# A change to a kernel

A Trainium2 kernel in raw Bass. Each change is traced through the code before it is run; then its result is given, and at the end why.

## The inputs

From the reference program:

~~~python
D_MODEL = 1024
BATCH = 1
SEQ = 256
DEPTH = 1
SC_WIDTH = D_MODEL
CONV_K = 3
GMLP_WIDTH = D_MODEL
GMLP_GROUPS = 8
GMLP_GROUP_DIM = GMLP_WIDTH // GMLP_GROUPS
CHUNK = 128
N_EXPERTS = 32
TOP_K = 4
D_FF = D_MODEL
SWIGLU_LIMIT = 7.0
SWIGLU_ALPHA = 1.702
MOE_BLOCK = 256
NORM_EPS = 1e-6
D_IN = 3 * SC_WIDTH + 2 * GMLP_WIDTH + 2 * D_MODEL
kernel_name = "hybrid_conv_gmlp_moe_adaln_trunk"
_drawn_inputs = setup_inputs
def setup_inputs(seed: int = 0) -> dict:
    key = jax.random.key(seed)
    ks = jax.random.split(key, 19)
    def nrm(k, shape, std):
        return jax.random.normal(k, shape, jnp.float32) * std
    return {
        "x": nrm(ks[0], (BATCH, SEQ, D_MODEL), 1.0),
        "c": nrm(ks[1], (BATCH, D_MODEL), 1.0),
        "w_ada": nrm(ks[2], (DEPTH, D_MODEL, 6 * D_MODEL), 0.5 * D_MODEL ** -0.5),
        "b_ada": nrm(ks[3], (DEPTH, 6 * D_MODEL), 0.1),
        "norm_mix_g": 1.0 + nrm(ks[4], (DEPTH, D_MODEL), 0.05),
        "w_in": nrm(ks[5], (DEPTH, D_MODEL, D_IN), D_MODEL ** -0.5),
        "conv_w": nrm(ks[6], (DEPTH, CONV_K, SC_WIDTH), CONV_K ** -0.5),
        "w_spatial": nrm(ks[7], (DEPTH, GMLP_GROUPS, CHUNK, CHUNK), CHUNK ** -0.5),
        "b_spatial": 1.0 + nrm(ks[8], (DEPTH, GMLP_GROUPS, CHUNK), 0.1),
        "ln_v_g": 1.0 + nrm(ks[9], (DEPTH, GMLP_WIDTH), 0.05),
        "w_out": nrm(ks[10], (DEPTH, D_MODEL, D_MODEL), D_MODEL ** -0.5),
        "norm_ffn_g": 1.0 + nrm(ks[11], (DEPTH, D_MODEL), 0.05),
        "router_w": nrm(ks[12], (DEPTH, D_MODEL, N_EXPERTS), D_MODEL ** -0.5),
        "router_b": nrm(ks[13], (DEPTH, N_EXPERTS), 0.01),
        "w_gate_up": nrm(ks[14], (DEPTH, N_EXPERTS, D_MODEL, 2 * D_FF), D_MODEL ** -0.5),
        "b_gate_up": nrm(ks[15], (DEPTH, N_EXPERTS, 2 * D_FF), 0.02),
        "w_down": nrm(ks[16], (DEPTH, N_EXPERTS, D_FF, D_MODEL), D_FF ** -0.5),
        "b_down": nrm(ks[17], (DEPTH, N_EXPERTS, D_MODEL), 0.02),
        "final_norm_g": 1.0 + nrm(ks[18], (D_MODEL,), 0.05),
    }
def setup_inputs(seed=0):
    import zlib
    import numpy as np
    out = dict(_drawn_inputs(seed))
    spreads = {}
    factors = {'b_spatial': 3.601, 'ln_v_g': 6.097, 'router_b': 11.754, 'b_gate_up': 8.0, 'b_down': 8.0}
    for name, (base, spread) in spreads.items():
        noise = np.random.default_rng([zlib.crc32(name.encode()), seed]).standard_normal(out[name].shape)
        drawn = base * np.exp(spread * noise) if base else spread * noise
        out[name] = __import__('jax').numpy.asarray(drawn.astype(out[name].dtype))
    for name, factor in factors.items():
        out[name] = (out[name] * factor).astype(out[name].dtype)
    return out
~~~

## The kernel

This version passes the check below. Parts that the changes do not touch are left out, as marked.

~~~python
import concourse.bass as bass
from concourse import mybir
from contextlib import ExitStack
def hybrid_trunk(nc, x_in, c_in, w_ada, b_ada, norm_mix_g, w_in, conv_w, w_spatial, b_spatial, ln_v_g,
                 w_out, norm_ffn_g, router_w, router_b, w_gate_up, b_gate_up, w_down, b_down,
                 final_norm_g, out):
    f32r = mybir.dt.float32r
    f32, i32, u32, bf16 = mybir.dt.float32, mybir.dt.int32, mybir.dt.uint32, mybir.dt.bfloat16
    ALU, ACT, AX = mybir.AluOpType, mybir.ActivationFunctionType, mybir.AxisListType
    ds = bass.ds
    P = 128
    DEPTH, D, D_IN = w_in.shape
    T = x_in.shape[1]
    E = router_w.shape[2]
    FF = w_down.shape[2]
    NG = w_spatial.shape[1]
    TOP_K = 4
    LIMIT, ALPHA, EPS = 7.0, 1.702, 1e-6
    TA = T // P
    KT = D // P
    HALF = 512
    NH = D // HALF
    CAP = 32
    MAXR = T // CAP
    NQ = P // CAP
    QC = D // NQ
    KQ = QC // P
    ALL_ROUNDS = T * TOP_K // CAP + E
# ... lines 29 to 55 left out
    with ctx:
        def sb(name, shape, dt=f32):
            return ctx.enter_context(nc.sbuf_tensor(name, shape, dt))
        def sem(name):
            return ctx.enter_context(nc.semaphore(name))
# ... lines 61 to 79 left out
        HV = sb("HV", [P, TA, D])
        mod = sb("mod", [P, 3, HALF])
        EW = sb("EW", [P, 3 * HALF])
        b_gu = sb("b_gu", [P, HALF])
        ident = sb("ident", [P, P])
        iota = sb("iota", [P, CAP])
        pos = sb("pos", [P, TA, E])
        wts = sb("wts", [P, TA, E])
        cols = sb("cols", [P, 7 * KT])
        stat = sb("stat", [P, 64])
# ... lines 90 to 111 left out
        hf = tmp[:, D:3 * D].rearrange("p (k t) -> p k t", t=T)
        rows = EW[0:7 * KT, HALF:HALF + P]
        row_sum = stat[:, 58:59]
        gffn = EW[0:64, 2 * HALF:3 * HALF]
        gffn_all = EW[:, 2 * HALF:3 * HALF]
        gate = [sig, stmp]
        b_dn = EW[:, 0:HALF]
        part = EW[:, 2 * HALF:2 * HALF + T]
        wT = EW[:, 2 * HALF + T:2 * HALF + 2 * T]
        onehot = mod[:, 0, 0:8 * E].rearrange("p (n e) -> p n e", e=E)
        logits = mod[:, 0, 8 * E:10 * E].rearrange("p (a e) -> p a e", a=TA)
        mask = mod[:, 0, 10 * E:11 * E].bitcast(bf16).rearrange("p (a e) -> p a e", a=TA)
        top = mod[:, 0, 12 * E:12 * E + 16].rearrange("p (a j) -> p a j", a=TA)
        topi = mod[:, 0, 12 * E + 16:12 * E + 32].bitcast(u32).rearrange("p (a j) -> p a j", a=TA)
        topf = mod[:, 0, 12 * E + 32:12 * E + 48].rearrange("p (a j) -> p a j", a=TA)
        topw = mod[:, 0, 12 * E + 48:12 * E + 56].rearrange("p (a j) -> p a j", a=TA)
# ... lines 128 to 141 stand in the diff
        n_rounds = rounds[:, 0:E]
        freed = rounds[:, E:2 * E]
        total = rounds[:, 2 * E:2 * E + 1]
        expert_of = rounds[:, 3 * E:3 * E + ALL_ROUNDS + 1]
        expert_at = rounds[:, 5 * E + 1:6 * E + 1]
        UNITS = 6
        PLACE = ("spare", 2, 0, 8, 9, 1, 3, 4, 5, 6, 7, "trio")
        TURN = 2
        TURNS = (E - 2) // TURN
        USES = TURN * UNITS // SLOTS
        assert TURNS * TURN + 2 == E and USES * SLOTS == TURN * UNITS and SLOTS == EARLY + 2 == len(PLACE)
# ... lines 153 to 161 left out
        def down_row(u, k):
            return unit_pair(u)[:, k // KQ, (k % KQ) * D:(k % KQ + 1) * D]
        def paired(v):
            return v.rearrange("p (c q) -> p q c", q=KQ)
        def halves(v):
            return v.rearrange("p (q c) -> p q c", q=KQ)
        work = trio[:, 1, :]
        S = work[:, 0:256].rearrange("p (a s) -> p a s", a=TA)
        Sw = work[:, 256:512].rearrange("p (a s) -> p a s", a=TA)
        gfq = work[:, 640:640 + QC]
        sel = work[:, 896:896 + P].rearrange("p (j s) -> p j s", j=4)
        hg = work[:, 1024:1024 + QC]
        hTg = work[:, 1280:1280 + QC].rearrange("p (q s) -> p q s", q=KQ)
        actT = work[:, 1536:1536 + QC].rearrange("p (q s) -> p q s", q=KQ)
# ... lines 176 to 182 stand in the diff
        GU, Ub, Db, Xb = B[4], B[5], B[6], B[7]
        G = GU[:, 0:QC]
        ranks = B[4][:, 0:3 * E]
        s_x = sem("s_x"); s_rows = sem("s_rows"); s_bada_rest = sem("s_bada_rest"); s_first = [sem(f"s_first{c}") for c in range(PARTS)]; s_aside = [sem(f"s_aside{r}") for r in range(2)]; s_gffn = sem("s_gffn")
        s_ws = sem("s_ws"); s_bs = sem("s_bs"); s_lng = sem("s_lng"); s_rw = sem("s_rw")
        s_bgu = sem("s_bgu"); s_bdn = sem("s_bdn"); s_gfin = sem("s_gfin"); s_out = sem("s_out")
# ... lines 189 to 192 left out
        dve_step = sem("dve_step")
# ... lines 194 to 206 left out
        hh_ready = sem("hh_ready"); hl_ready = sem("hl_ready")
        mix_done = sem("mix_done"); gm_sb = sem("gm_sb")
        x2_ready = sem("x2_ready"); xs_ready = sem("xs_ready"); x2_sq = sem("x2_sq"); x2_var = sem("x2_var"); x2_std = sem("x2_std")
        fs_row = sem("fs_row"); fs_done = sem("fs_done"); fh_done = sem("fh_done")
        fhT_done = sem("fhT_done"); fhT_ready = sem("fhT_ready"); shl_done = sem("shl_done"); shl_ready = sem("shl_ready"); h2_ready = sem("h2_ready"); h2T_done = sem("h2T_done"); h2T_act = sem("h2T_act"); h2T_dve = sem("h2T_dve")
# ... lines 212 to 218 stand in the diff
        gathered = sem("gathered"); hg_ready = sem("hg_ready"); hTg_done = sem("hTg_done")
        hTg_ready = sem("hTg_ready"); gu_done = sem("gu_done"); gmin_ready = sem("gmin_ready")
        sig_ready = sem("sig_ready"); gs_ready = sem("gs_ready"); swT_done = sem("swT_done")
        swT_ready = sem("swT_ready"); clip_done = sem("clip_done")
        act_ready = sem("act_ready"); actT_done = sem("actT_done"); actT_ready = sem("actT_ready")
        down_done = sem("down_done"); released = sem("released")
        y_all = sem("y_all"); x3_sq = sem("x3_sq"); x3_var = sem("x3_var"); x3_std = sem("x3_std"); o_ready = sem("o_ready"); xg_ready = sem("xg_ready"); oa_ready = sem("oa_ready"); rst_ready = sem("rst_ready")
# ... lines 226 to 229 left out
        gu_v = w_gate_up[0].rearrange("e (g p q) n -> e g p (q n)", p=P, q=KQ)
        dn_v = w_down[0].rearrange("e (h g p q) n -> e h p g (q n)", h=2, p=P, q=KQ)
        bgu_v = b_gate_up[0].rearrange("e (s g c) -> g e s c", s=2, g=NQ)
        SS, VAR, STD, RST = 0, 4, 6, 8
        VS, NMU, VSS, VVAR, VSTD, VRST = 10, 14, 16, 18, 20, 22
        SS2, VAR2, STD2, RST2 = 24, 30, 32, 34
        SS3, VAR3, STD3, RST3 = 36, 42, 44, 46
        WARM = 49
        EPS_AT = 48
# ... lines 239 to 276 left out
        def _(sp):
            sp.dma_start(x_sb[:, :, :], x_in[0].rearrange("(a p) n -> p a n", p=P)).then_inc(s_x, 16)
            for n, (kind, s, h) in enumerate(units):
# ... lines 280 to 310 left out
                if n == split_units[3]:
                    for j in range(4):
                        sp.dma_start(mod[32 * j:32 * j + 32, 1:3, :], ba[j][1:3].partition_broadcast(32)).then_inc(s_bada_rest, 16)
                if n == split_units[5]:
# ... lines 315 to 322 left out
                    for i in range(TA * NH):
                        h_dn = i % NH
                        sp.dma_start(b_dn[E * i:E * i + E, :], b_down[0][:, h_dn * HALF:(h_dn + 1) * HALF]).then_inc(s_bdn, 16)
            def load(u, e):
# ... lines 327 to 329 left out
                else:
                    sp.dma_start(unit_pair(u), dn_v[e, j - NQ]).then_inc(s_unit[u % SLOTS], 16)
# ... lines 332 to 350 left out
            load(10, 1)
            sp.wait_ge(x_added, 1)
            load(11, 1)
            def freed_before(q):
# ... lines 355 to 369 stand in the diff
            before, e = next_expert(E - 1 - TURN, UNITS, last=True)
            u = UNITS * E - 1
            sp.wait_ge(released, before + UNITS)
            for g, s_half in enumerate((s_unit[u % SLOTS], s_last)):
                sp.dma_start(unit_pair(u)[:, g, :], dn_v[e, 1, :, g, :]).then_inc(s_half, 16)
# ... lines 375 to 384 stand in the diff
            done = [0]
            def one(ins, signal):
                ins.then_inc(pool_step, 1)
                done[0] += 1
                pool.wait_ge(pool_step, done[0])
                if signal is not None:
                    pool.nop().then_inc(signal, 1)
            G_ = nc.gpsimd
            one(G_.memset(ident[:, :], 0.0), None)
            one(G_.affine_select(out=ident[:, :], in_=ident[:, :], compare_op=ALU.not_equal, fill=1.0,
                                 base=0, pattern=[[-1, P]], channel_multiplier=1), c_ident)
            one(G_.iota(iota[:, :], pattern=[[1, CAP]], base=0, channel_multiplier=0,
                        allow_small_or_imprecise_dtypes=True), c_iota)
            one(G_.iota(pcol, pattern=[[1, 1]], base=0, channel_multiplier=1,
                        allow_small_or_imprecise_dtypes=True), c_pcol)
            one(G_.memset(stat[:, EPS_AT:EPS_AT + 1], EPS), c_eps)
            pool.wait_ge(s_ws, 16)
            one(G_.affine_select(out=ws_nat, in_=ws_nat, compare_op=ALU.is_ge, fill=0.0,
                                 base=0, pattern=[[0, NG], [-1, P]], channel_multiplier=1), ws_masked)
            one(G_.memset(below, 1.0), None)
            one(G_.affine_select(out=below, in_=below, compare_op=ALU.is_gt, fill=0.0,
                                 base=0, pattern=[[1, P]], channel_multiplier=-1), None)
            one(G_.memset(ones, 1.0), None)
            one(G_.memset(stack, 0.0), None)
            for j in range(4):
                v = stack[32 * j:32 * j + 32, :]
                one(G_.affine_select(out=v, in_=v, compare_op=ALU.not_equal, fill=1.0,
                                     base=0, pattern=[[-1, E]], channel_multiplier=1), c_late if j == 3 else None)
            pool.wait_ge(lg_done, 1)
            one(G_.memset(yw, 0.0), y_zero)
            one(G_.memset(SwT, 0.0), y_zero)
            one(G_.iota(handicap, pattern=[[-1, E]], base=0, channel_multiplier=0,
                        allow_small_or_imprecise_dtypes=True), None)
            for q in range(FIXED):
                one(G_.memset(handicap[:, q:q + 1], float(E * E * (FIXED - q))), None)
            one(G_.iota(rank_at[:, 0:FIXED], pattern=[[1, FIXED]], base=0, channel_multiplier=0,
# ... lines 421 to 429 stand in the diff
        def _(act):
            A = nc.scalar.activation
            act.dma_start(rows[4 * KT:5 * KT, :], c_in[0].rearrange("(k p) -> k p", p=P)).then_inc(s_rows, 16)
            act.dma_start(rows[0:KT, :], norm_mix_g[0].rearrange("(k p) -> k p", p=P)).then_inc(s_rows, 16)
            act.dma_start(rows[KT:4 * KT, :], conv_w[0].rearrange("j (k p) -> (j k) p", p=P)).then_inc(s_rows, 16)
            act.dma_start(rows[5 * KT:7 * KT, :], b_ada[0][0:2 * D].rearrange("(k p) -> k p", p=P)).then_inc(s_rows, 16)
            act.wait_ge(cols_ready, 1)
            A(cT, cols[:, 4 * KT:5 * KT], ACT.Silu).then_inc(silu_done, 1)
            act.wait_ge(s_x, 16)
            for a in range(TA):
                A(junk[a], x_sb[:, a, :], ACT.Square, accum_out=stat[:, SS + a:SS + a + 1]).then_inc(x_sq, 1)
            act.wait_ge(x_var, 1)
            A(stat[:, STD:STD + TA], stat[:, VAR:VAR + TA], ACT.Sqrt).then_inc(x_std, 1)
            def split_high(j, cs=None):
                n = split_units[j]
                src = raw_slot(n).rearrange("p (k n) -> p k n", k=KT)
                for c in range(pieces[j]) if cs is None else cs:
# ... lines 447 to 452 left out
                    A(part_of(wh[j % 2], c, j), part_of(src, c, j), ACT.Copy).then_inc(split_h, 1)
            for side in range(PARTS):
# ... lines 455 to 458 left out
                for k in (k0 + 2, k0 + 3):
                    A(hf[:, k, :], B[k // 2][:, T * (k % 2):T * (k % 2) + T], ACT.Identity,
                      scale=scm[:, k:k + 1], bias=shm[:, k:k + 1]).then_inc(hT_act, 1)
                act.wait_ge(hT_dve, 2 * side + 2)
                A(two_of(hh, 2 * side), two_of(hf, 2 * side), ACT.Copy).then_inc(hh_ready, 1)
                act.wait_ge(hT_act, 2 * side + 2)
                A(two_of(hh, 2 * side + 1), two_of(hf, 2 * side + 1), ACT.Copy).then_inc(hh_ready, 1)
                split_high(side, range(1, V_PIECES))
            split_high(2)
            for h in range(NH):
                for a in range(TA):
                    act.wait_ge(v_done, NH * h + a + 1)
                    A(HV[:, a, h * HALF:(h + 1) * HALF], B[4 + 2 * h + a][:, :], ACT.Gelu,
                      accum_out=stat[:, VS + 2 * a + h:VS + 2 * a + h + 1]).then_inc(v_gelu, 1)
            split_high(3)
            act.wait_ge(v_mu, 1)
            for a in range(TA):
                A(junk[a], HV[:, a, :], ACT.Square, bias=stat[:, NMU + a:NMU + a + 1],
                  accum_out=stat[:, VSS + a:VSS + a + 1]).then_inc(v_sq, 1)
            act.wait_ge(v_var, 1)
            A(stat[:, VSTD:VSTD + TA], stat[:, VVAR:VVAR + TA], ACT.Sqrt).then_inc(v_std, 1)
            def m_high(h, b):
                act.wait_ge(m_sum, 2 * h + b + 1)
                A(mh[:, 4 * h + 2 * b:4 * h + 2 * b + 2, :], accB[:, 2 * b:2 * b + 2, :], ACT.Copy).then_inc(mh_ready, 1)
            for h in range(NH):
                for n, s in enumerate(SECTIONS):
                    for b in range(2):
# ... lines 486 to 494 left out
                        if s == SC_C:
                            if h > 0:
                                act.wait_ge(m_sum, 2 * (h - 1) + b + 1)
                            A(accA[:, 2 * b:2 * b + 2, :], bank.rearrange("p (t n) -> p t n", n=T), ACT.Copy).then_inc(sec_act, 1)
                        elif s == U_:
                            if h > 0:
                                act.wait_ge(m_sum, 2 * (h - 1) + b + 1)
                            A(accC[:, 2 * b:2 * b + 2, :], bank.rearrange("p (t n) -> p t n", n=T), ACT.Gelu).then_inc(sec_act, 1)
                        else:
# ... lines 504 to 509 left out
                            A(sig, bank, ACT.Sigmoid).then_inc(sec_act, 1)
# ... lines 511 to 513 left out
            for h in range(NH):
                for q in range(4):
                    A(gate[h][32 * q:32 * q + 32, :], mod[32 * h:32 * h + 32, 1, :], ACT.Copy).then_inc(gm_sb, 1)
            A(stat[:, WARM:WARM + 1], stat[:, VVAR:VVAR + 1], ACT.Sqrt).then_inc(act_step, 1)
            for n in range(TA * NH):
                act.wait_ge(x2_ready, n + 1)
                a, h = n % TA, n // TA
                A(gffn_all, x_sb[:, a, h * HALF:(h + 1) * HALF], ACT.Square,
                  accum_out=stat[:, SS2 + 2 * a + h:SS2 + 2 * a + h + 1]).then_inc(x2_sq, 1)
                act.wait_ge(x2_sq, n + 1)
                if n == TA - 1:
                    for a2 in range(TA):
                        act.wait_ge(h2T_done, a2 + 1)
                        A(hT[:, 0:QW, a2 * P:(a2 + 1) * P], B[a2][:, :].rearrange("p (k t) -> p k t", t=P), ACT.Copy).then_inc(h2T_act, 1)
            act.wait_ge(x2_var, 1)
            A(stat[:, STD2:STD2 + TA], stat[:, VAR2:VAR2 + TA], ACT.Sqrt).then_inc(x2_std, 1)
            act.wait_ge(h2T_done, 4)
            A(hT[:, QW:KT, P:T], B[3][:, :].rearrange("p (k t) -> p k t", t=P), ACT.Copy).then_inc(h2T_act, 1)
            act.wait_ge(part_done, 1)
            A(part, B[6][:, 0:T], ACT.Copy).then_inc(part_ready, 1)
            act.wait_ge(top_ready, 1)
            for a in range(TA):
                A(topw[:, a, :], top[:, a, 0:TOP_K], ACT.Exp, bias=negm[:, a:a + 1],
                  accum_out=esum[:, a:a + 1]).then_inc(exp_done, 1)
            act.wait_ge(gathered, 1)
            A(halves(hg), paired(Db[:, 0:QC]), ACT.Copy).then_inc(hg_ready, 1)
            act.wait_ge(wT_done, 1)
            A(wT, B[7][:, 0:T], ACT.Copy).then_inc(wT_ready, 1)
            def one_round(n):
                act.wait_ge(gmin_ready, n + 1)
                A(sg, gs, ACT.Sigmoid, scale=ALPHA).then_inc(sig_ready, 1)
                act.wait_ge(gathered, n + 2)
                A(halves(hg), paired(Db[:, 0:QC]), ACT.Copy).then_inc(hg_ready, 1)
                act.wait_ge(actT_done, n + 1)
                A(actT, Xb[:, 0:QC].rearrange("p (q s) -> p q s", q=KQ), ACT.Copy).then_inc(actT_ready, 1)
                act.wait_ge(swT_done, n + 1)
                A(SwT, Ub[:, 0:T], ACT.Copy).then_inc(swT_ready, 1)
            act.wait_ge(table_ready, 2)
            n_all = act.value_load(total, min_val=E, max_val=ALL_ROUNDS)
# ... lines 553 to 577 stand in the diff
            steps = [0]
            def step(ins):
                steps[0] += 1
                ins.then_inc(dve_step, 1)
                dve.wait_ge(dve_step, steps[0])
# ... lines 583 to 585 left out
            step(V.scalar_tensor_tensor(cols[:, 6 * KT:7 * KT], cols[:, 6 * KT:7 * KT], 1.0, cols[:, 0:KT], ALU.add, ALU.mult))
            dve.wait_ge(c_ident, 1)
            V.tensor_reduce(row_sum, ident[:, 0:P:32], AX.X, ALU.add).then_inc(sums_ready, 1)
            dve.wait_ge(silu_done, 1)
            V.tensor_copy(cond, cT.unsqueeze(2).broadcast_to([P, KT, 32])).then_inc(cond_ready, 1)
            dve.wait_ge(x_sq, TA)
            V.tensor_scalar(stat[:, VAR:VAR + TA], stat[:, SS:SS + TA], 1.0 / D, EPS, ALU.mult, ALU.add).then_inc(x_var, 1)
            dve.wait_ge(x_std, 1)
            step(V.reciprocal(stat[:, RST:RST + TA], stat[:, STD:STD + TA]))
            for a in range(TA):
                V.tensor_scalar(HV[:, a, :], x_sb[:, a, :], stat[:, RST + a:RST + a + 1], None, ALU.mult).then_inc(xn_ready, 1)
            def add_bias(i):
# ... lines 598 to 600 left out
                V.tensor_tensor(mod[:, i, :], B[7][:, :], mod[:, i, :], ALU.add).then_inc(mod_ready, 1)
# ... lines 602 to 606 left out
            for side in range(PARTS):
                k0 = side * KT // PARTS
                ks = slice(k0, k0 + KT // PARTS)
                for g in range(2):
# ... lines 611 to 613 left out
                    V.tensor_copy(mod[:, g, :], first_bank(side, g)[:, :]).then_inc(part_row, 1)
# ... lines 615 to 623 left out
                V.tensor_tensor(scm[:, ks], scm[:, ks], cols[:, 6 * KT + k0:6 * KT + k0 + QW], ALU.add).then_inc(scale_ready, 1)
                dve.wait_ge(scale_ready, side + 1)
                dve.wait_ge(xnT_done, 1)
                for k in (k0, k0 + 1):
                    V.tensor_scalar(hf[:, k, :], B[k // 2][:, T * (k % 2):T * (k % 2) + T],
                                    scm[:, k:k + 1], shm[:, k:k + 1], ALU.mult, ALU.add).then_inc(hT_dve, 1)
# ... lines 630 to 634 left out
            def weigh(i, q):
# ... lines 636 to 644 left out
                V.scalar_tensor_tensor(weighed[:, :, :], w[:, 1], cT[:, 2 * q + 1:2 * q + 2], weighed[:, :, :], ALU.mult, ALU.add).then_inc(ada_used, 1)
                dve.wait_ge(ada_used, 4 * i + q + 1)
                if q == 3:
                    dve.nop().then_inc(weighed_ready, 1)
# ... lines 649 to 653 left out
            V.tensor_scalar(stat[:, NMU:NMU + TA], stat[:, NMU:NMU + TA], -1.0 / D, None, ALU.mult).then_inc(v_mu, 1)
            dve.wait_ge(v_sq, TA)
            V.tensor_scalar(stat[:, VVAR:VVAR + TA], stat[:, VSS:VSS + TA], 1.0 / D, EPS, ALU.mult, ALU.add).then_inc(v_var, 1)
# ... lines 657 to 659 left out
            for a in range(TA):
                step(V.tensor_scalar(HV[:, a, :], HV[:, a, :], stat[:, NMU + a:NMU + a + 1],
                                     stat[:, VRST + a:VRST + a + 1], ALU.add, ALU.mult))
                V.tensor_tensor(HV[:, a, :], HV[:, a, :], lng, ALU.mult).then_inc(v_ready, 1)
# ... lines 664 to 670 left out
            for h in range(NH):
                for n, s in enumerate(SECTIONS):
                    for b in range(2):
# ... lines 674 to 704 left out
                        elif s == U_:
                            c = 2 * h + b
                            dve.wait_ge(sp_done, c + 1)
                            bias = bs_all[:, 4 * h + 2 * b:4 * h + 2 * b + 2, :].unsqueeze(2).broadcast_to([P, 2, TA, P])
                            V.tensor_tensor(stmp.rearrange("p (t a n) -> p t a n", t=2, a=TA),
                                            B[6][:, :].rearrange("p (t a n) -> p t a n", t=2, a=TA), bias, ALU.add).then_inc(sp_used, 1)
# ... lines 711 to 713 left out
                        elif s == GATE_B:
# ... lines 715 to 717 left out
                            V.tensor_tensor(accB[:, two, :], accB[:, two, :], accC[:, two, :], ALU.add).then_inc(m_sum, 1)
# ... lines 719 to 731 left out
            V.scalar_tensor_tensor(mod[0:64, 2, :], mod[0:64, 2, :], 1.0, gffn, ALU.add, ALU.mult).then_inc(fs_row, 1)
            dve.wait_ge(fs_row, 1)
            for g in range(NQ):
                V.tensor_copy(gfq[CAP * g:CAP * g + CAP, :], mod[64 + 32 * (g // 2):96 + 32 * (g // 2), 2, (g % 2) * QC:(g % 2) * QC + QC]).then_inc(gf_used, 1)
# ... lines 736 to 738 left out
            V.tensor_tensor(b_dn[2 * E:4 * E, :], b_dn[2 * E:4 * E, :], mod[2 * E:4 * E, 2, :], ALU.mult).then_inc(gf_used, 1)
            for n in range(TA * NH):
                a, h = n % TA, n // TA
                cs = slice(h * HALF, (h + 1) * HALF)
# ... lines 743 to 745 left out
                V.tensor_tensor(x_sb[:, a, cs], x_sb[:, a, cs], HV[:, a, cs], ALU.add).then_inc(x2_ready, 1)
                dve.wait_ge(x2_ready, n + 1)
                dve.wait_ge(fs_done, h + 1)
                V.tensor_tensor(HV[:, a, cs], x_sb[:, a, cs], B[6 + h][:, :], ALU.mult).then_inc(xs_ready, 1)
            dve.wait_ge(x2_sq, TA * NH)
            step(V.tensor_tensor(stat[:, VAR2:VAR2 + TA], stat[:, SS2:SS2 + 4:2], stat[:, SS2 + 1:SS2 + 4:2], ALU.add))
            V.tensor_scalar(stat[:, VAR2:VAR2 + TA], stat[:, VAR2:VAR2 + TA], 1.0 / D, EPS, ALU.mult, ALU.add).then_inc(x2_var, 1)
# ... lines 753 to 756 left out
            def h_norm(h, a):
                cs = slice(h * HALF, (h + 1) * HALF)
                dve.wait_ge(fh_done, h + 1)
                V.scalar_tensor_tensor(HV[:, a, cs], HV[:, a, cs], stat[:, RST2 + a:RST2 + a + 1], B[4 + h][:, :], ALU.mult, ALU.add).then_inc(h2_ready, 1)
# ... lines 761 to 764 left out
            V.tensor_tensor(shl, B[0][:, 0:E], rb, ALU.add).then_inc(shl_ready, 1)
# ... lines 766 to 776 left out
            oh = onehot.rearrange("p (a j) e -> p a j e", a=TA)
            for a in range(TA):
                step(V.tensor_tensor(oh[:, a], iota[:, 0:E].unsqueeze(1).broadcast_to([P, TOP_K, E]),
                                     topf[:, a, 0:TOP_K].unsqueeze(2).broadcast_to([P, TOP_K, E]), ALU.is_equal))
            for a in range(TA):
                V.tensor_reduce(mask[:, a, :], oh[:, a].rearrange("p j e -> p e j"), AX.X, ALU.max).then_inc(mask_ready, 1)
            h_norm(1, 1)
            dve.wait_ge(exp_done, TA)
            dve.wait_ge(mask_ready, TA)
            step(V.reciprocal(esum, esum))
# ... lines 787 to 792 stand in the diff
            def select(e):
                for a in range(TA):
                    V.tensor_scalar(S[:, a, :].rearrange("p (g s) -> p g s", g=NQ), iota[:, :].unsqueeze(1).broadcast_to([P, NQ, CAP]),
                                    pos[:, a, ds(e, 1)], None, ALU.is_equal).then_inc(s_ready, 1)
            def select_weighted(e):
                for a in range(TA):
                    V.tensor_scalar(Sw[:, a, :].rearrange("p (g s) -> p g s", g=NQ), iota[:, :].unsqueeze(1).broadcast_to([P, NQ, CAP]),
                                    pos[:, a, ds(e, 1)], wts[:, a, ds(e, 1)], ALU.is_equal, ALU.mult).then_inc(sw_ready, 1)
            def select_bias(e):
                V.tensor_copy(sel, ident[:, :].rearrange("p (g e) -> p g e", g=NQ)[:, :, ds(e, 1)].broadcast_to([P, NQ, CAP])).then_inc(sel_ready, 1)
# ... lines 803 to 822 stand in the diff
            step(V.tensor_scalar(ahead, key, key_turned[:, 0:1], 0.0, ALU.is_gt, ALU.add, accum_out=rank_col))
            step(V.transpose(key_turned, rank_at))
            step(V.transpose(rank_row, rank_col.broadcast_to([P, E])))
            step(V.scalar_tensor_tensor(hit_more, rank_row, key_turned[:, 0:1], nover, ALU.is_equal, ALU.mult, accum_out=more_col))
            step(V.scalar_tensor_tensor(hit_id, rank_row, key_turned[:, 0:1], iota[:, 0:E], ALU.is_equal, ALU.mult, accum_out=id_col))
# ... lines 828 to 836 stand in the diff
            step(V.tensor_scalar(passed, upto, pcol[:, 0:1], 0.0, ALU.is_le, ALU.add, accum_out=owner))
            step(V.scalar_tensor_tensor(hit_round, iota[:, 0:E], owner, id_row, ALU.is_equal, ALU.mult, accum_out=expert_col))
            step(V.transpose(round_row, expert_col.broadcast_to([P, E])))
            for n in range(0, ALL_ROUNDS + 1, E):
                k = min(E, ALL_ROUNDS + 1 - n)
                V.tensor_copy(expert_of[:, n:n + k], round_row[n:n + 1, 0:k]).then_inc(list_ready, 1)
            dve.wait_ge(list_ready, 3)
            def one_round(n):
                e = dve.value_load(expert_of[0:1, ds(n + 1, 1)], min_val=0, max_val=E - 1)
                dve.wait_ge(gathered, n + 1)
                dve.wait_ge(pos_moved, n + 1)
                select(e)
                dve.wait_ge(gu_done, n + 1)
                V.tensor_scalar(halves(gs), paired(GU[:, 0:QC]), LIMIT, None, ALU.min).then_inc(gmin_ready, 1)
                V.tensor_scalar(halves(ua), paired(GU[:, QC:2 * QC]), LIMIT, -LIMIT, ALU.min, ALU.max).then_inc(clip_done, 1)
                dve.wait_ge(sig_ready, n + 1)
                V.tensor_tensor(gs, gs, sg, ALU.mult).then_inc(gs_ready, 1)
                dve.wait_ge(gs_ready, n + 1)
                dve.wait_ge(clip_done, n + 1)
                V.scalar_tensor_tensor(ua, ua, 1.0, gs, ALU.add, ALU.mult).then_inc(act_ready, 1)
                dve.wait_ge(hTg_done, n + 2)
                V.tensor_copy(hTg, G[:, 0:QC].rearrange("p (q s) -> p q s", q=KQ)).then_inc(hTg_ready, 1)
                dve.wait_ge(swT_done, n + 1)
                select_weighted(e)
                select_bias(e)
                dve.wait_ge(sw_ready, TA * n + 2 * TA)
                V.tensor_scalar(pos[:, :, ds(e, 1)], pos[:, :, ds(e, 1)], -float(CAP), None, ALU.add).then_inc(pos_moved, 1)
                dve.wait_ge(down_done, n + 1)
                V.tensor_tensor(yw, Db[:, 0:QC], gfq, ALU.mult).then_inc(yw_ready, 1)
            dve.wait_ge(table_ready, 2)
            n_all = dve.value_load(total, min_val=E, max_val=ALL_ROUNDS)
# ... lines 868 to 884 stand in the diff
            WARM_LOAD, WARM_SPLIT, WARM_RANK = 24, 24, 16
            TR = nc.tensor.transpose
            def arrived(n):
                pe.wait_ge(*landed(n))
# ... lines 889 to 892 left out
            def product(o, k, left, right):
                for n, (i, j) in enumerate(((0, 0), (0, 1), (1, 0))):
# ... lines 895 to 898 left out
            TR(B[6][:, 0:7 * KT], rows, ident[0:7 * KT, 0:7 * KT]).then_inc(rowsT_done, 1)
# ... lines 900 to 980 left out
            for h in range(NH):
                for i, s in enumerate(SECTIONS):
                    j = NH + NS * h + i
                    for b in range(2):
# ... lines 985 to 996 left out
                        for tt in range(2):
                            for k in range(KT):
                                split_ready(j, k)
                                cs = slice(P * (2 * b + tt), P * (2 * b + tt) + P)
# ... lines 1001 to 1009 left out
            def spread(dst, i, j, signal):
                rows_ = slice(32 * j, 32 * j + 32)
                M(dst[:, :], ident[rows_, 32 * j:32 * j + 1].broadcast_to([32, P]), mod[rows_, i, :], start=True, stop=True).then_inc(signal, 1)
# ... lines 1013 to 1077 left out
            t.then_inc(x_added, 1)
# ... lines 1079 to 1085 left out
            def gather():
                for a in range(TA):
                    for g in range(NQ):
                        t = M(Db[CAP * g:CAP * g + CAP, 0:QC], S[:, a, CAP * g:CAP * g + CAP], HV[:, a, g * QC:(g + 1) * QC],
                              start=(a == 0), stop=(a == TA - 1))
                t.then_inc(gathered, 1)
            def turn(dst, src, signal):
                for q in range(KQ):
                    t = TR(dst[:, P * q:P * q + P], src[:, P * q:P * q + P], ident[:, :])
                t.then_inc(signal, 1)
# ... lines 1096 to 1118 stand in the diff
            pe.reg_mov(rnd, 0)
            def stream(dst, src, rows_of, u0, turns, first, split=False):
                per = KQ if rows_of is gate_up_row else 2 * KQ
                for k in range(KT):
                    u = u0 + k // per
                    if k % per == 0:
                        pe.wait_ge(s_unit[u % SLOTS], 16 * (USES * turns + unit_uses(u)))
                    if split and k == KT - KQ:
                        pe.wait_ge(s_last, 16)
                    for g in range(NQ):
                        w = rows_of(u, k % per)
                        o = dst[CAP * g:CAP * g + CAP, :]
                        if rows_of is gate_up_row:
                            w = w[:, :, g * QC:(g + 1) * QC]
# ... lines 1133 to 1140 left out
            def bias():
                for g in range(NQ):
                    M(GU[CAP * g:CAP * g + CAP, :], sel[:, g, :], b_gu[:, :], start=True, stop=False)
            def scatter(n, last=False):
                for q in range(2):
                    pe.wait_ge(spread_out, 2 * NQ * n + NQ * (q + 1))
                    for a in range(TA):
                        for h in range(NH):
                            g = 2 * h + (q + a) % 2
                            rows_ = slice(CAP * g, CAP * g + CAP)
                            M(Yb[a][h][:, (g % 2) * QC:(g % 2) * QC + QC], SwT[rows_, a * P:(a + 1) * P], yw[rows_, :],
                              start=False, stop=True, skip_group_check=True).then_inc(y_all if last and q == 1 else spread_out, 1)
# ... lines 1153 to 1155 left out
            def one_round(r, turns, split):
                n = pe.snap(rnd, min_val=0, max_val=ALL_ROUNDS)
                u0 = UNITS * r
                pe.wait_ge(sel_ready, n + 1)
                pe.wait_ge(hTg_ready, n + 1)
                bias()
                stream(GU, hTg, gate_up_row, u0, turns, False).then_inc(gu_done, 1)
# ... lines 1163 to 1166 left out
                pe.nop().then_inc(released, 1)
# ... lines 1168 to 1171 left out
                pe.wait_ge(hg_ready, n + 2)
# ... lines 1173 to 1175 left out
                for a in range(TA):
                    t = TR(Ub[:, a * P:(a + 1) * P], Sw[:, a, :], ident[:, :])
                t.then_inc(swT_done, 1)
                pe.wait_ge(actT_ready, n + 1)
                stream(Db[:, 0:QC], actT, down_row, u0 + NQ, turns, True, split).then_inc(down_done, 1)
                pe.wait_ge(down_done, n + 1)
                pe.nop().then_inc(released, 1)
                pe.reg_add(rnd, rnd, 1)
            def expert(e, r, turns, split=False):
                more = pe.value_load(n_rounds[0:1, ds(e, 1)], min_val=1, max_val=MAXR)
                with pe.Fori(0, more):
                    one_round(r, turns, split)
            with nc.Fori(0, TURNS, engines=[pe.engine], hint_back_edge=True) as i:
                for r in range(TURN):
# ... lines 1190 to 1195 stand in the diff
            pe.wait_ge(hTg_ready, n + 1)
            wait_outputs(n)
            scatter(n, last=True)
_INS = ["x", "c", "w_ada", "b_ada", "norm_mix_g", "w_in", "conv_w", "w_spatial", "b_spatial", "ln_v_g",
        "w_out", "norm_ffn_g", "router_w", "router_b", "w_gate_up", "b_gate_up", "w_down", "b_down",
# ... lines 1201 to 1217 left out
~~~

## The check

Each version is built for the chip and then run in the instruction-level simulator with its race detector on. The run must end, and the outputs must be finite and agree with the reference within bounds. A version can fail by a data race, a semaphore race, a deadlock, NaN or inf, wrong values, a read of memory that it has not written, or a refusal by the build. The simulator fills memory that was never written with NaN and refuses most reads of bytes that still belong to an earlier tile.

## Change 1, to the kernel above

~~~diff
--- before.py
+++ after.py
@@ -128,14 +128,15 @@
         negm = mod[:, 0, 12 * E + 56:12 * E + 58]
         esum = mod[:, 0, 12 * E + 58:12 * E + 60]
         shl = mod[:, 0, 12 * E + 64:13 * E + 64]
-        over = mod[:, 0, 0:E * (MAXR - 1)].rearrange("p (e m) -> p e m", e=E)
-        nover = mod[:, 0, E * (MAXR - 1):E * MAXR]
-        FIXED = 2
+        over = mod[:, 1, 9 * E:(8 + MAXR) * E].rearrange("p (e m) -> p e m", e=E)
+        nover = mod[:, 0, 14 * E:15 * E]
+        FIXED = 5
         def order_row(i):
             return mod[:, 0, E * i:E * i + E] if i < 7 else mod[:, 0, E * (i + 1):E * (i + 2)]
         handicap, rank_at = mod[:, 1, 7 * E:8 * E], mod[:, 1, 8 * E:9 * E]
         key, key_turned, ahead, rank_row, hit_id, hit_more = [order_row(i) for i in range(6)]
-        id_row, more_row, unit_row, upto, passed, hit_round, round_row = [order_row(6 + i) for i in range(7)]
+        id_row, more_row, _, upto, passed, hit_round, round_row = [order_row(6 + i) for i in range(7)]
+        unit_row = mod[:, 0, 15 * E:16 * E]
         rank_col, id_col, more_col, owner, expert_col, place_rank = [stat[:, 51 + i:52 + i] for i in range(6)]
         rounds = mod[0:1, 1, 0:6 * E + 1].bitcast(i32)
         pcol = stat[:, 50:51]
@@ -176,7 +177,7 @@
         wts4 = work[:, 1536:1536 + TA * P].rearrange("p (a n) -> p a n", a=TA)
         SwT = work[:, 1792:1792 + T]
         yw = EW[:, HALF + QC:HALF + 2 * QC]
-        gs, sg, ua = EW[:, 0:QC], EW[:, HALF:HALF + QC], EW[:, 2 * HALF:2 * HALF + QC]
+        gs, sg, ua = mod[:, 2, 0:QC], EW[:, HALF:HALF + QC], EW[:, 2 * HALF:2 * HALF + QC]
         gfin = unit_pair(UNITS * (E - 2) + 2)[:, 0, 0:D]
         B = [ctx.enter_context(nc.psum_tensor(f"B{n}", [P, HALF], f32)) for n in range(8)]
         Yb = [B[0:NH], B[NH:2 * NH]]
@@ -212,7 +213,7 @@
         part_done = sem("part_done"); part_ready = sem("part_ready"); lg_done = sem("lg_done")
         top_ready = sem("top_ready"); exp_done = sem("exp_done"); mask_ready = sem("mask_ready")
         wts_ready = sem("wts_ready"); rank_done = sem("rank_done"); wT_done = sem("wT_done")
-        wT_ready = sem("wT_ready"); table_ready = sem("table_ready"); order_ready = sem("order_ready"); list_ready = sem("list_ready"); c_order = sem("c_order"); x_added = sem("x_added"); y_zero = sem("y_zero"); pos_moved = sem("pos_moved"); over_ready = sem("over_ready")
+        wT_ready = sem("wT_ready"); table_ready = sem("table_ready"); order_ready = sem("order_ready"); first_freed = sem("first_freed"); opened = sem("opened"); list_ready = sem("list_ready"); c_order = sem("c_order"); x_added = sem("x_added"); y_zero = sem("y_zero"); pos_moved = sem("pos_moved"); over_ready = sem("over_ready")
         yw_ready = sem("yw_ready"); spread_out = sem("spread_out"); c_eps = sem("c_eps"); gf_used = sem("gf_used")
         s_unit = [sem(f"s_unit{n}") for n in range(SLOTS)]; s_last = sem("s_last")
         s_ready = sem("s_ready"); sw_ready = sem("sw_ready"); sel_ready = sem("sel_ready")
@@ -355,15 +356,20 @@
                 return sp.value_load(freed[0:1, ds(q, 1)], min_val=0, max_val=UNITS * ALL_ROUNDS)
             def expert_in(q):
                 return sp.value_load(expert_at[0:1, ds(q, 1)], min_val=0, max_val=E - 1)
-            def next_expert(q, u0, last=False):
+            def next_expert(q, u0, last=False, e=None):
                 before = freed_before(q)
-                e = expert_in(q + TURN)
+                if e is None:
+                    e = expert_in(q + TURN)
                 for j in range(UNITS - 1 if last else UNITS):
                     sp.wait_ge(released, before + (j + 1))
                     load(u0 + j, e)
                 return before, e
+            assert FIXED >= 2 * TURN
+            sp.wait_ge(first_freed, 1)
+            for q in range(TURN):
+                next_expert(q, UNITS * q, e=q + TURN)
             sp.wait_ge(order_ready, 2)
-            with sp.Fori(0, TURNS - 1) as i:
+            with sp.Fori(1, TURNS - 1) as i:
                 for r in range(TURN):
                     next_expert(TURN * i + r, UNITS * r)
             next_expert(E - 2 - TURN, 0)
@@ -375,10 +381,10 @@
             before = freed_before(E - 2)
             sp.wait_ge(released, before + 3)
             sp.dma_start(gfin, final_norm_g[:].partition_broadcast(P)).then_inc(s_gfin, 16)
-            for h in range(NH):
-                cs = slice(h * HALF, (h + 1) * HALF)
-                sp.wait_ge(o_ready, h + 1)
-                sp.dma_start(out[0, P:2 * P, cs], HV[:, 1, cs]).then_inc(s_out, 16)
+            for n in range(TA * NH - 1):
+                a, cs = n // NH, slice(n % NH * HALF, (n % NH + 1) * HALF)
+                sp.wait_ge(o_ready, n + 1)
+                sp.dma_start(out[0, a * P:(a + 1) * P, cs], HV[:, a, cs]).then_inc(s_out, 16)
             sp.wait_ge(s_out, 16 * TA * NH)
         @block.gpsimd
         def _(pool):
@@ -421,9 +427,11 @@
                         allow_small_or_imprecise_dtypes=True), None)
             thirds = rank_at[:, FIXED:E].rearrange("p (g t) -> p t g", t=3)
             few = (E - FIXED) // 3
-            for t, (step, base) in enumerate(((1, FIXED), (-1, E - 1), (1, FIXED + few))):
-                one(G_.iota(thirds[:, t, :], pattern=[[step, few]], base=base, channel_multiplier=0,
-                            allow_small_or_imprecise_dtypes=True), c_order if t == 2 else None)
+            MILD = 2
+            for to, n, step, base in ((thirds[:, 0, 0:MILD], MILD, 1, FIXED + few - MILD), (thirds[:, 0, MILD:few], few - MILD, 1, FIXED),
+                                      (thirds[:, 1, :], few, -1, E - 1), (thirds[:, 2, :], few, 1, FIXED + few)):
+                one(G_.iota(to, pattern=[[step, n]], base=base, channel_multiplier=0,
+                            allow_small_or_imprecise_dtypes=True), c_order if base == FIXED + few else None)
             pool.nop().then_inc(yw_ready, 1)
             pool.nop().then_inc(swT_ready, 1)
         @block.scalar
@@ -553,25 +561,28 @@
             with nc.Fori(0, n_all, engines=[act.engine], hint_back_edge=True) as n:
                 one_round(n)
             A(stat[:, WARM:WARM + 1], stat[:, VVAR:VVAR + 1], ACT.Sqrt).then_inc(act_step, 1)
-            act.wait_ge(y_all, TA * NH)
-            squares = [EW[:, HALF * n:HALF * n + HALF] for n in range(3)] + [HV[:, 1, 0:HALF]]
-            for n in range(TA * NH):
-                a, h = n // NH, n % NH
-                A(squares[n], Yb[a][h][:, :], ACT.Square,
-                  accum_out=stat[:, SS3 + 2 * a + h:SS3 + 2 * a + h + 1]).then_inc(x3_sq, 1)
+            squares = [EW[:, 0:HALF], mod[:, 2, :], EW[:, 2 * HALF:3 * HALF], HV[:, 0, HALF:2 * HALF]]
+            def square(n):
+                act.wait_ge(y_all, n + 1)
+                if n == TA * NH - 1:
+                    act.wait_ge(xg_ready, 1)
+                A(squares[n], Yb[n // NH][n % NH][:, :], ACT.Square,
+                  accum_out=stat[:, SS3 + n:SS3 + n + 1]).then_inc(x3_sq, 1)
+            def deviation(a):
+                act.wait_ge(x3_var, a + 1)
+                A(stat[:, STD3 + a:STD3 + a + 1], stat[:, VAR3 + a:VAR3 + a + 1], ACT.Sqrt, scale=1.0 / D,
+                  bias=stat[:, EPS_AT:EPS_AT + 1]).then_inc(x3_std, 1)
             act.wait_ge(c_eps, 1)
-            act.wait_ge(x3_var, 1)
-            A(stat[:, STD3:STD3 + TA], stat[:, VAR3:VAR3 + TA], ACT.Sqrt, scale=1.0 / D,
-              bias=stat[:, EPS_AT:EPS_AT + 1]).then_inc(x3_std, 1)
-            act.wait_ge(rst_ready, 1)
-            for h in range(NH):
-                cs = slice(h * HALF, (h + 1) * HALF)
-                act.wait_ge(xg_ready, h + 1)
-                A(HV[:, 0, cs], HV[:, 0, cs], ACT.Copy, scale=stat[:, RST3:RST3 + 1]).then_inc(oa_ready, 1)
-            for h in range(NH):
-                cs = slice(h * HALF, (h + 1) * HALF)
-                act.wait_ge(oa_ready, h + 1)
-                act.dma_start(out[0, 0:P, cs], HV[:, 0, cs]).then_inc(s_out, 16)
+            for n in range(3):
+                square(n)
+            deviation(0)
+            square(3)
+            deviation(1)
+            act.wait_ge(rst_ready, 2)
+            cs = slice(HALF, 2 * HALF)
+            A(HV[:, 1, cs], HV[:, 1, cs], ACT.Copy, scale=stat[:, RST3 + 1:RST3 + 2]).then_inc(oa_ready, 1)
+            act.wait_ge(oa_ready, 1)
+            act.dma_start(out[0, P:2 * P, cs], HV[:, 1, cs]).then_inc(s_out, 16)
         @block.vector
         def _(dve):
             V = nc.vector
@@ -787,6 +798,7 @@
             step(V.tensor_tensor(topw, topw, esum.unsqueeze(2).broadcast_to([P, TA, TOP_K]), ALU.mult))
             for a in range(TA):
                 step(V.tensor_tensor(oh[:, a], oh[:, a], topw[:, a, :].unsqueeze(2).broadcast_to([P, TOP_K, E]), ALU.mult))
+            step(V.memset(unit_row, 1.0))
             dve.wait_ge(rank_done, 1)
             step(V.scalar_tensor_tensor(pos[:, :, :], ranks[:, 0:TA * E].rearrange("p (a e) -> p a e", a=TA), 1.0, mask, ALU.add, ALU.mult))
             step(V.tensor_scalar(pos[:, :, :], pos[:, :, :], -1.0, None, ALU.add))
@@ -803,20 +815,22 @@
             dve.wait_ge(c_iota, 1)
             dve.wait_ge(c_ident, 1)
             select(0)
-            for a in range(TA):
-                V.tensor_reduce(wts[:, a, :], oh[:, a].rearrange("p j e -> p e j"), AX.X, ALU.add).then_inc(wts_ready, 1)
-            dve.wait_ge(wts_ready, TA)
-            V.tensor_copy(wts4.rearrange("p a (r e) -> p a r e", e=E), wts[:, :, :].unsqueeze(2).broadcast_to([P, TA, P // E, E])).then_inc(wts_ready, 1)
             step(V.scalar_tensor_tensor(over, ranks[:, TA * E:TA * E + E].unsqueeze(2).broadcast_to([P, E, MAXR - 1]), 1.0 / CAP,
                                         iota[:, 1:MAXR].unsqueeze(1).broadcast_to([P, E, MAXR - 1]), ALU.mult, ALU.is_gt))
             step(V.tensor_reduce(nover, over, AX.X, ALU.add))
             V.tensor_scalar(n_rounds[:, 0:FIXED], nover[0:1, 0:FIXED], 1.0, None, ALU.add).then_inc(table_ready, 1)
+            step(V.tensor_tensor_scan(upto[:, 0:FIXED], unit_row[:, 0:FIXED], nover[:, 0:FIXED], 0.0, ALU.add, ALU.add))
+            V.tensor_scalar(freed[:, 0:FIXED], upto[0:1, 0:FIXED], float(UNITS), -float(UNITS), ALU.mult, ALU.add).then_inc(first_freed, 1)
+            select_bias(0)
+            dve.wait_ge(hTg_done, 1)
+            V.tensor_copy(hTg, G[:, 0:QC].rearrange("p (q s) -> p q s", q=KQ)).then_inc(hTg_ready, 1)
+            for a in range(TA):
+                V.tensor_reduce(wts[:, a, :], oh[:, a].rearrange("p j e -> p e j"), AX.X, ALU.add).then_inc(wts_ready, 1)
+            dve.wait_ge(wts_ready, TA)
+            V.tensor_copy(wts4.rearrange("p a (r e) -> p a r e", e=E), wts[:, :, :].unsqueeze(2).broadcast_to([P, TA, P // E, E])).then_inc(wts_ready, 1)
             select_weighted(0)
-            select_bias(0)
             dve.wait_ge(sw_ready, TA)
             V.tensor_scalar(pos[:, :, 0:1], pos[:, :, 0:1], -float(CAP), None, ALU.add).then_inc(pos_moved, 1)
-            dve.wait_ge(hTg_done, 1)
-            V.tensor_copy(hTg, G[:, 0:QC].rearrange("p (q s) -> p q s", q=KQ)).then_inc(hTg_ready, 1)
             dve.wait_ge(c_order, 1)
             step(V.scalar_tensor_tensor(key, nover, float(E), handicap, ALU.mult, ALU.add))
             step(V.transpose(key_turned, key))
@@ -828,9 +842,8 @@
             step(V.transpose(more_row, more_col.broadcast_to([P, E])))
             step(V.transpose(id_row, id_col.broadcast_to([P, E])))
             V.tensor_copy(expert_at, id_row[0:1, :]).then_inc(order_ready, 1)
-            step(V.memset(unit_row, 1.0))
             step(V.tensor_tensor_scan(upto, unit_row, more_row, 0.0, ALU.add, ALU.add))
-            V.tensor_scalar(freed, upto[0:1, :], float(UNITS), -float(UNITS), ALU.mult, ALU.add).then_inc(order_ready, 1)
+            V.tensor_scalar(freed[:, FIXED:E], upto[0:1, FIXED:E], float(UNITS), -float(UNITS), ALU.mult, ALU.add).then_inc(order_ready, 1)
             V.tensor_scalar(n_rounds[:, FIXED:E], more_row[0:1, FIXED:E], 1.0, None, ALU.add).then_inc(order_ready, 1)
             V.tensor_copy(total, upto[0:1, E - 1:E]).then_inc(table_ready, 1)
             dve.wait_ge(c_pcol, 1)
@@ -868,17 +881,26 @@
             with nc.Fori(0, n_all, engines=[dve.engine], hint_back_edge=True) as n:
                 one_round(n)
             dve.wait_ge(s_gfin, 16)
-            for h in range(NH):
-                dve.wait_ge(x3_sq, h + 1)
-                V.tensor_tensor(HV[:, 0, h * HALF:(h + 1) * HALF], Yb[0][h][:, :], gfin[:, h * HALF:(h + 1) * HALF], ALU.mult).then_inc(xg_ready, 1)
-            dve.wait_ge(x3_sq, TA * NH)
-            V.tensor_tensor(stat[:, VAR3:VAR3 + TA], stat[:, SS3:SS3 + 4:2], stat[:, SS3 + 1:SS3 + 4:2], ALU.add).then_inc(x3_var, 1)
-            dve.wait_ge(x3_std, 1)
-            V.reciprocal(stat[:, RST3:RST3 + TA], stat[:, STD3:STD3 + TA]).then_inc(rst_ready, 1)
-            dve.wait_ge(rst_ready, 1)
-            for h in range(NH):
-                cs = slice(h * HALF, (h + 1) * HALF)
-                V.scalar_tensor_tensor(HV[:, 1, cs], Yb[1][h][:, :], stat[:, RST3 + 1:RST3 + 2], gfin[:, cs], ALU.mult, ALU.mult).then_inc(o_ready, 1)
+            halves_of = [slice(h * HALF, (h + 1) * HALF) for h in range(NH)]
+            dve.wait_ge(y_all, TA * NH)
+            V.tensor_tensor(HV[:, 1, halves_of[1]], Yb[1][1][:, :], gfin[:, halves_of[1]], ALU.mult).then_inc(xg_ready, 1)
+            def variance(a):
+                dve.wait_ge(x3_sq, NH * (a + 1))
+                V.tensor_tensor(stat[:, VAR3 + a:VAR3 + a + 1], stat[:, SS3 + 2 * a:SS3 + 2 * a + 1], stat[:, SS3 + 2 * a + 1:SS3 + 2 * a + 2], ALU.add).then_inc(x3_var, 1)
+            def inverse(a):
+                dve.wait_ge(x3_std, a + 1)
+                V.reciprocal(stat[:, RST3 + a:RST3 + a + 1], stat[:, STD3 + a:STD3 + a + 1]).then_inc(rst_ready, 1)
+                dve.wait_ge(rst_ready, a + 1)
+            def output(a, h):
+                cs = halves_of[h]
+                V.scalar_tensor_tensor(HV[:, a, cs], Yb[a][h][:, :], stat[:, RST3 + a:RST3 + a + 1], gfin[:, cs], ALU.mult, ALU.mult).then_inc(o_ready, 1)
+            variance(0)
+            inverse(0)
+            output(0, 0)
+            variance(1)
+            output(0, 1)
+            inverse(1)
+            output(1, 0)
         @block.tensor
         def _(pe):
             M = nc.tensor.matmul
@@ -1096,23 +1118,21 @@
             def open_sum(a, h):
                 rows_ = slice(E * (NH * a + h), E * (NH * a + h) + E)
                 M(Yb[a][h][:, :], wT[rows_, a * P:(a + 1) * P], b_dn[rows_, :],
-                  start=False, stop=True, skip_group_check=True).then_inc(spread_out, 1)
+                  start=False, stop=True, skip_group_check=True).then_inc(opened, 1)
             keep_warm(WARM_RANK, B[7])
             pe.wait_ge(s_ready, TA)
             pe.wait_ge(h2_ready, TA * NH)
             gather()
-            pe.wait_ge(wts_ready, TA + 1)
-            for a in range(TA):
-                t = TR(B[7][:, a * P:(a + 1) * P], wts4[:, a, :], ident[:, :])
-            t.then_inc(wT_done, 1)
             pe.wait_ge(hg_ready, 1)
             pe.wait_ge(table_ready, 1)
             turn(G, hg, hTg_done)
-            pe.wait_ge(wT_ready, 1)
-            pe.wait_ge(gf_used, NQ + 1)
-            for a in range(TA):
-                for h in range(NH):
-                    open_sum(a, h)
+            pe.wait_ge(wts_ready, TA + 1)
+            for a in range(TA):
+                t = TR(B[7][:, a * P:(a + 1) * P], wts4[:, a, :], ident[:, :])
+            t.then_inc(wT_done, 1)
+            pe.wait_ge(x_added, 1)
+            for _ in range(NQ):
+                pe.nop().then_inc(spread_out, 1)
             pe.wait_ge(y_zero, 2)
             pe.wait_ge(s_bgu, 16 * NQ)
             rnd = pe.alloc_register("pe_round")
@@ -1190,6 +1210,14 @@
                     expert(TURN * i + r, r, i)
                 pe.wait_ge(order_ready, 3)
             expert(E - 2, 0, TURNS)
+            n = pe.snap(rnd, min_val=1, max_val=ALL_ROUNDS)
+            pe.wait_ge(spread_out, 2 * NQ * n + NQ)
+            pe.wait_ge(wT_ready, 1)
+            pe.wait_ge(gf_used, NQ + 1)
+            for a in range(TA):
+                for h in range(NH):
+                    open_sum(a, h)
+            pe.wait_ge(opened, NH * TA)
             expert(E - 1, 1, TURNS, split=True)
             n = pe.snap(rnd, min_val=0, max_val=ALL_ROUNDS)
             pe.wait_ge(swT_ready, n + 1)
~~~

### Trace

1. Diff by hunk (E=32, MAXR=8, NQ=4, UNITS=6, TURNS=15):
 - Aliases: `over` to `mod[:,1,9E:16E]`, `nover` to `mod[:,0,14E:15E]`, `unit_row` to `15E:16E`, FIXED 2 to 5.
 - `gs` from `EW[:,0:QC]` to `mod[:,2,0:QC]`.
 - New semaphores `first_freed`, `opened`.
 - SP: turn 0 of loads peeled, loop from 1; output DMAs for n=0..2.
 - Pool: `rank_at[:, FIXED:E]` filled by four iotas.
 - ACT: tail squares, deviations and output scaling, per half.
 - DVE: early memset of `unit_row`; first scan and `freed[0:5]`; `sel` and `hTg` before `wts`; later scan writes only `freed[5:]`.
 - DVE tail reordered.
 - PE: `turn` before the wts transposes; `open_sum` moved behind expert E-2; four nops on `spread_out`.

2. Alias widths. `over` needs E*7=224 columns; 9E to 16E is 224. In section 1, `rounds` ends at 6E+1 and `handicap`/`rank_at` hold 7E to 9E, so no overlap. Could PE or ACT still be reading section 1? ACT's gate copies read `mod[0:64,1]` and PE spreads the rest. DVE waits `fh_done` in `h_norm`, and Pool already writes all 128 partitions of 7E:9E after `lg_done`, downstream of the shift products. `over` comes later, after `rank_done`. Some waits are in omitted lines, but the printed `n_rounds` and Pool writes sit in the same rows. Closed by the order through the logits.

3. Section 0. `shl` is 12E+64 = 14E to 15E, exactly where `nover` goes. `shl` is an addend of the logits, which precede `top`, so it is dead before `nover`. `unit_row` at 480:512 lies past `shl`. `upto` is order_row(9) = 10E:11E, the bytes of `mask`. The first scan now writes `upto[:,0:5]` early. Is `mask` still live? PE's use ends at `rank_done`; the `pos` step using `mask` is stepped before. `wts` is reduced from `oh` in 0:8E, and neither `over`, `nover`, `unit_row` nor `upto` touches 0:8E now. That explains why `wts` can move after `over`. `key` at 0:E is written after the wait `wts_ready` TA. Later rows up to `round_row` at 13E:14E stop short of `nover`. Closed.

4. First scan: state = (1 + state) + nover, so `upto[q]` counts rounds through q, and `freed[q]=6*upto-6` on partition 0. It is stepped, so the reader of `upto` is safe. The later full scan uses `more_row`. For positions 0..4 the keys are 1024*(5-q)+32*nover-q. The largest 32*nover is 224, under the gap 1024, so ranks 0..4 are experts 0..4 and `more_row[q]=nover[q]`. The two scans agree on the prefix.

5. `rank_at`: E-FIXED=27, few=9. Iotas: thirds 0 gets 12,13 then 5..11; thirds 1 gets 31..23; thirds 2 gets 14..22. With 0..4 that is each of 0..31 once. Signal: bases are 12, 5, 31, 14, and `base == FIXED + few` is 14, only the last, so `c_order` rises once after all; `one` waits for each instruction.

6. SP. q=0: `next_expert(0,0,e=2)`, q=1: `next_expert(1,6,e=3)`; both are below FIXED, so the literal experts match. `freed[0:2]` is ordered by `first_freed`. Then `order_ready` 2 covers `expert_at` and `freed[5:]`; i=1 uses q=2,3, and i=13 uses q=26,27, followed by 28 and the split last. The load count per slot is unchanged. `order_ready` still gets three increments, and PE waits for 3 before reading `n_rounds[2]`. No deadlock: DVE reaches `first_freed` without any expert release.

7. DVE now waits `hTg_done` before making `wts`. PE must reach `turn` without `wts`: it waits `s_ready` 2, `h2_ready` 4, then gathers; `hg_ready` 1 comes from ACT after `gathered`; `table_ready` 1 precedes in DVE. The wts transposes follow `turn`, at `wts_ready` 3. No cycle. `turn` overwrites `ranks` in B[4] only after `table_ready`, issued after the stepped `over`, the last reader.

8. Removing PE's early `wT_ready` wait: what keeps PE from overwriting B[7] (Xb) while ACT copies `wT`? `turn` into Xb needs `ua`, whose `act_ready` is after `sig_ready`; ACT issues Sigmoid after the wT copy. The Trainium skill (PSUM page) calls ScalarE's queue strict FIFO, so Sigmoid's signal covers the earlier copy. Exact waits before that turn are left out; the data dependence on `ua` requires them. `wts4` shares bytes with `actT`, but ACT waits `wT_done` before reaching any `actT` write.

9. Delayed operands of `open_sum`: `b_dn` is EW 0:512, `wT` is EW 1280:1536. In the rounds `sg` is 512:768, `yw` 768:1024, `ua` 1024:1280. The old `gs` at 0:256 would have destroyed `b_dn`; it is now in `mod[:,2,0:256]`. That section's last readers before the rounds are the PE spread (DVE waited `fs_done`) and DVE's gfq and b_dn products, all finished. ACT's Sigmoid reads `gs` after `gmin_ready`; the next `gs` write, DVE's product with `sg`, waits for `sig_ready`. Nothing printed clobbers `b_dn` or `wT`.

10. `spread_out`. Four nops give 4 once `x_added` is 1. Those nops carry no engine completion themselves, but the x matmul is covered by the explicit wait. Scatter(0): q=0 waits 4, brings 8; q=1 waits 8, brings 12. After n rounds the value is 8n+4, and the new wait is `2*NQ*n+NQ`=8n+4: all earlier scatters are complete. Minimum n=31 here. No other increment can satisfy it early, as each scatter half waits for the preceding one. `open_sum` then adds to Yb with start=False; four row tiles go to four different banks, and `opened` 4 precedes expert 31's scatter. The skill's has_written rule gives accumulation since x had already written those columns. Bias is added exactly once.

11. Tail. `y_all` rises in order (0,0),(0,1),(1,0),(1,1), matching square(n). PE's matmuls complete in program order, so each count covers its bank. DVE reads B[3] for `xg_ready`; ACT's square(3) waits for it, so the two never read B[3] together. output(0,0) reads B[0] after x3_sq 2, while ACT can only be in B[2] or waiting for B[3]. output(0,1) reads B[1] after variance(1), i.e. x3_sq 4. That same wait orders square(3)'s junk write to `HV[:,0,512:1024]` before output(0,1) overwrites it. output(1,0) reads B[2] after x3_sq 4.

12. Does ACT's junk hit live data? EW 0:512 and 1024:1536 and `mod[:,2,:]` are read by PE and DVE only before the final scatter, which waits on the last `yw`. `HV` gathers precede the final scatter in PE order. Could `xg`'s write to `HV[:,1,512:]` meet an `HV` gather? It waits `y_all` 4; closed.

13. Final statistics: SS3+n equals SS3+2a+h; variance(a) reads both columns after x3_sq 2(a+1). Each deviation and reciprocal waits its own count. ACT scales `HV[:,1,512:]` after `rst_ready` 2, and it has met `xg_ready`. Its DMA waits `oa_ready` 1. SP sends n=0:(0,0), n=1:(0,1), n=2:(1,0), equal to the `o_ready` order; `s_out` totals 64. All outputs are covered once.

14. Weighing: no fault found. The riskiest access is the late `open_sum` on Yb and on long-lived `b_dn`/`wT`. It is closed by `pe.wait_ge(spread_out, 2 * NQ * n + NQ)`, by `pe.wait_ge(opened, NH * TA)` and by the moved `gs`. A residue remains in the omitted waits around B[7]. The forecast is a pass.

Verdict before the run: it passes the check (chance of passing: 83 in 100).

### Result

The version passed the check. It also gave the right result on a Trainium2 chip.

## Why change 1 passed

A near version failed with a data race:

~~~text
PsumBankConflict: PSUM bank conflict (core 0): PE WRITE(B4) and the earlier DVE READ(B4) both use PSUM bank 4, partitions 0-31, and nothing orders them: the earlier instruction is DVE instruction #199 and engine PE is only synchronized with DVE instructions through #198.
[cut]
~~~

From that version to this one:

~~~diff
--- before.py
+++ after.py
@@ -129,6 +129,6 @@
         esum = mod[:, 0, 12 * E + 58:12 * E + 60]
         shl = mod[:, 0, 12 * E + 64:13 * E + 64]
-        over = mod[:, 0, 0:E * (MAXR - 1)].rearrange("p (e m) -> p e m", e=E)
-        nover = mod[:, 0, E * (MAXR - 1):E * MAXR]
+        over = mod[:, 1, 9 * E:(8 + MAXR) * E].rearrange("p (e m) -> p e m", e=E)
+        nover = mod[:, 0, 14 * E:15 * E]
         FIXED = 5
         def order_row(i):
@@ -136,5 +136,6 @@
         handicap, rank_at = mod[:, 1, 7 * E:8 * E], mod[:, 1, 8 * E:9 * E]
         key, key_turned, ahead, rank_row, hit_id, hit_more = [order_row(i) for i in range(6)]
-        id_row, more_row, unit_row, upto, passed, hit_round, round_row = [order_row(6 + i) for i in range(7)]
+        id_row, more_row, _, upto, passed, hit_round, round_row = [order_row(6 + i) for i in range(7)]
+        unit_row = mod[:, 0, 15 * E:16 * E]
         rank_col, id_col, more_col, owner, expert_col, place_rank = [stat[:, 51 + i:52 + i] for i in range(6)]
         rounds = mod[0:1, 1, 0:6 * E + 1].bitcast(i32)
@@ -1124,4 +1125,5 @@
             gather()
             pe.wait_ge(hg_ready, 1)
+            pe.wait_ge(table_ready, 1)
             turn(G, hg, hTg_done)
             pe.wait_ge(wts_ready, TA + 1)
@@ -1132,5 +1134,4 @@
             for _ in range(NQ):
                 pe.nop().then_inc(spread_out, 1)
-            pe.wait_ge(table_ready, 1)
             pe.wait_ge(y_zero, 2)
             pe.wait_ge(s_bgu, 16 * NQ)
~~~

The easiest place to break was bank 4. `ranks = B[4][:, 0:3 * E]` and `G = GU[:, 0:QC]` are both B[4], and `turn(G, hg, hTg_done)` overwrites the ranks with the turned `hg`. DVE's last reader of `ranks` is `step(V.scalar_tensor_tensor(over, ranks[:, TA * E:TA * E + E]...`; `table_ready` rises two DVE instructions later, after that step has been waited for. This version puts `pe.wait_ge(table_ready, 1)` directly before `turn`.

The near version has that wait only after `turn` and the nops. There `turn` waits on `gathered` through `hg_ready`, and so on `s_ready` from `select(0)`, which DVE issues before `over`. The message fits: PE WRITE(B4) against DVE READ(B4), PE synchronized through #198, the reader being #199. The message does not name the lines; likely #198 is the second `select(0)` instruction and #199 the `over` instruction, which follows it directly.

The rule comes from the message, and the PSUM page agrees: two engines on one bank and quadrant must be kept apart by a semaphore. The near version also kept `over` on `mod[:, 0, 0:E * (MAXR - 1)]`, the bytes of `onehot`, although `wts` is now reduced from `oh` afterwards. That is a second fault in it, and its effect was not run.

The trace in hindsight. Step 7 decided it: `turn` "overwrites `ranks` in B[4] only after `table_ready`, issued after the stepped `over`, the last reader". Step 3 closed the alias risk by seeing that `oh` in 0:8E stays untouched.

Two steps are false in detail. Step 4 gives the first five keys a `-q` term, but `G_.memset(handicap[:, q:q + 1], float(E * E * (FIXED - q)))` replaces the iota's value there, so those keys are 1024*(5-q)+32*nover; the order 0..4 still holds. Step 11 says "ACT can only be in B[2] or waiting for B[3]". After `x3_var` 1 and `xg_ready` 1, ACT may be in square(3) reading B[3] during output(0,0); that is still not B[0], so the conclusion stands.

Steps 2, 8 and 14 admitted left-out waits around section 1 and B[7]; the pass settles these in the simulator, and the right result on the chip agrees with it.

To carry over. When a consumer that overwrites a shared PSUM bank is moved earlier past other work, check that a semaphore raised after the last reader of the old contents still stands before the overwriting instruction.
